# A change to a kernel

A Trainium2 kernel in Tile. Each change is traced through the code before it is run; then its result is given, and at the end why.

## The inputs

From the reference program:

~~~python
D_MODEL = 1024
BATCH = 1
SEQ = 1024
DEPTH = 2
DEC_BATCH = 1
DEC_SEQ = 512
PAST_LEN = 128
GRID_W = 64
POOL_WIDTH = 512
POOL_GROUPS = 4
POOL_GROUP_DIM = POOL_WIDTH // POOL_GROUPS
POOL_WINDOWS = (2, 4, 8, 16)
MLSTM_HEADS = 4
MLSTM_HEAD_DIM = 128
MLSTM_WIDTH = MLSTM_HEADS * MLSTM_HEAD_DIM
MLSTM_CHUNK = 128
CONV_WIDTH = 3
N_DIRS = 2
IN0_SIZES = (POOL_WIDTH, POOL_WIDTH, MLSTM_WIDTH, MLSTM_WIDTH, MLSTM_WIDTH, MLSTM_WIDTH, N_DIRS * MLSTM_HEADS, N_DIRS * MLSTM_HEADS)
IN0_WIDTH = sum(IN0_SIZES)
IN0_SPLIT_POINTS = tuple(int(s) for s in np.cumsum(IN0_SIZES)[:-1])
OUT0_WIDTH = POOL_WIDTH + MLSTM_WIDTH
ATTN_HEADS = 8
KV_HEADS = 2
HEAD_DIM = 128
ATTN_WIDTH = ATTN_HEADS * HEAD_DIM
KV_WIDTH = KV_HEADS * HEAD_DIM
Q_BLOCK = 128
ROPE_THETA = 10000.0
AXIS_DIM = HEAD_DIM // 2
IN1_SIZES = (ATTN_WIDTH, KV_WIDTH, KV_WIDTH, ATTN_WIDTH)
IN1_WIDTH = sum(IN1_SIZES)
IN1_SPLIT_POINTS = tuple(int(s) for s in np.cumsum(IN1_SIZES)[:-1])
LN_EPS = 1e-5
def setup_inputs(seed: int = 0) -> dict:
    key = jax.random.key(seed)
    ks = jax.random.split(key, 24)
    f32 = jnp.float32
    nrm = lambda k, shape: jax.random.normal(k, shape, f32)
    return {
        'x_prompt': nrm(ks[0], (BATCH, SEQ, D_MODEL)),
        'x_sample': nrm(ks[1], (DEC_BATCH, DEC_SEQ, D_MODEL)),
        'w_in_even': nrm(ks[2], (N_EVEN, D_MODEL, IN0_WIDTH)) * D_MODEL ** -0.5,
        'w_pool': nrm(ks[3], (N_EVEN, POOL_GROUPS, POOL_GROUP_DIM, POOL_GROUP_DIM)) * POOL_GROUP_DIM ** -0.5,
        'pool_scale': 1.0 + 0.1 * nrm(ks[4], (N_EVEN, POOL_WIDTH)),
        'conv_w': nrm(ks[5], (N_EVEN, CONV_WIDTH, MLSTM_WIDTH)) * CONV_WIDTH ** -0.5,
        'conv_b': 0.02 * nrm(ks[6], (N_EVEN, MLSTM_WIDTH)),
        'w_q_m': nrm(ks[7], (N_EVEN, MLSTM_HEADS, MLSTM_HEAD_DIM, MLSTM_HEAD_DIM)) * MLSTM_HEAD_DIM ** -0.5,
        'w_k_m': nrm(ks[8], (N_EVEN, MLSTM_HEADS, MLSTM_HEAD_DIM, MLSTM_HEAD_DIM)) * MLSTM_HEAD_DIM ** -0.5,
        'b_gate_i': 0.1 * nrm(ks[9], (N_EVEN, N_DIRS, MLSTM_HEADS)),
        'b_gate_f': 3.0 + 3.0 * jax.random.uniform(ks[10], (N_EVEN, N_DIRS, MLSTM_HEADS), f32),
        'mh_norm_g': 1.0 + 0.02 * nrm(ks[11], (N_EVEN, MLSTM_WIDTH)),
        'skip': 1.0 + 0.1 * nrm(ks[12], (N_EVEN, MLSTM_WIDTH)),
        'w_out_even': nrm(ks[13], (N_EVEN, OUT0_WIDTH, D_MODEL)) * (OUT0_WIDTH ** -0.5 * BETA),
        'w_in_odd': nrm(ks[14], (N_ODD, D_MODEL, IN1_WIDTH)) * D_MODEL ** -0.5,
        'q_norm_g': 1.0 + 0.02 * nrm(ks[15], (N_ODD, HEAD_DIM)),
        'k_norm_g': 1.0 + 0.02 * nrm(ks[16], (N_ODD, HEAD_DIM)),
        'w_out_odd': nrm(ks[17], (N_ODD, ATTN_WIDTH, D_MODEL)) * (ATTN_WIDTH ** -0.5 * BETA),
        'ln_g': 1.0 + 0.02 * nrm(ks[18], (DEPTH, D_MODEL)),
        'ln_b': 0.02 * nrm(ks[19], (DEPTH, D_MODEL)),
    }
def setup_inputs(seed=0):
    import zlib
    import numpy as np
    out = dict(_drawn_inputs(seed))
    spreads = {}
    factors = {'pool_scale': 4.528,
     'conv_b': 5.776,
     'b_gate_i': 8.0,
     'mh_norm_g': 8.0,
     'skip': 6.254,
     'w_in_odd': 3.381,
     'q_norm_g': 8.0,
     'k_norm_g': 8.0,
     'w_out_odd': 3.375}
    for name, (base, spread) in spreads.items():
        noise = np.random.default_rng([zlib.crc32(name.encode()), seed]).standard_normal(out[name].shape)
        drawn = base * np.exp(spread * noise) if base else spread * noise
        out[name] = __import__('jax').numpy.asarray(drawn.astype(out[name].dtype))
    for name, factor in factors.items():
        out[name] = (out[name] * factor).astype(out[name].dtype)
    return out
~~~

## The kernel

This version passes the check below. Parts that the changes do not touch are left out, as marked.

~~~python
from contextlib import ExitStack
import numpy as np
import concourse.bass as bass
import concourse.tile as tile
from concourse import mybir
from concourse._compat import with_exitstack
F32 = mybir.dt.float32
F32R = mybir.dt.float32r
AF = mybir.ActivationFunctionType
ALU = mybir.AluOpType
AX = mybir.AxisListType
PSUM = bass.MemoryType.PSUM
DRAM = bass.MemoryType.DRAM
P = 128
D = 1024
KD = D // P
H = 4
DH = 128
TP, TS = 1024, 512
# ... lines 20 to 22 left out
WINDOWS = (2, 4, 8, 16)
M_INIT = -1e30
QK_SCALE = float(DH ** -0.5)
class Kern:
    def __init__(self, ctx, tc, a):
        self.ctx, self.tc, self.nc, self.a = ctx, tc, tc.nc, a
        self.seqs = {"p": (TP, "xT_p", "x_p"), "s": (TS, "xT_s", "x_s")}
# ... lines 30 to 35 stand in the diff
            self.vd[s] = d.tile([T // P, P, 512], F32, name=f"vd_{s}")
# ... lines 37 to 42 stand in the diff
    def load(self, out, in_):
        self.nc.sync.dma_start(out=out, in_=in_)
    def hi_pool(self, out, in_):
        self.nc.gpsimd.tensor_scalar(out, in_, 1.0, 0.0, ALU.mult, ALU.add)
    def hi_act(self, out, in_):
        self.nc.scalar.copy(out, in_)
    def lo_dve(self, out, in_, hi):
        self.nc.vector.tensor_tensor(out=out, in0=in_, in1=hi.bitcast(F32), op=ALU.subtract)
# ... lines 51 to 57 stand in the diff
        self.hi_pool(wh, raw)
        self.lo_dve(wl, raw, wh)
        return wh, wl
    def proj_f(self, src, xh, xl, groups, pool, tag, name):
        out = [pool.tile([P, 512], F32, tag=tag, name=f"{name}_{g}") for g in groups]
        for u in range(2):
            wh, wl = self.wunit(src[u], f"{name}u{u}")
            for kk in range(4):
                k = 4 * u + kk
                c = slice(kk * P, (kk + 1) * P)
                for o, g in zip(out, groups):
                    self.mm(o, wh[:, c], xh[k][g], k == 0, False)
                    self.mm(o, wh[:, c], xl[k][g], False, False)
                for o, g in zip(out, groups):
                    self.mm(o, wl[:, c], xh[k][g], False, k == KD - 1)
        return out
    def consts(self):
        nc, a = self.nc, self.a
        cp = self.cp = self.ctx.enter_context(self.tc.tile_pool(name="const", bufs=1))
# ... lines 77 to 86 left out
    def consts0(self, ctx):
        nc, a = self.nc, self.a
        cp = ctx.enter_context(self.tc.tile_pool(name="const0", bufs=1))
# ... lines 90 to 93 left out
        self.edge = cp.tile([P, 4, 16], F32, name="edge")
        self.load(self.edge, a["edge"])
        wg = cp.tile([P, KD, 16], F32, name="wg")
        self.load(wg, a["w0g"])
# ... lines 98 to 107 stand in the diff
                h = cp.tile([P, 512], F32R, name=f"{n}_h")
                l = cp.tile([P, 512], F32R, name=f"{n}_l")
                self.hi_pool(h, raw)
                self.lo_dve(l, raw, h)
                self.wsm[n] = (h, l)
# ... lines 113 to 148 stand in the diff
                                self.mm(acc[i], xh[k][g][:, c], wh, k == 0, False)
                                self.mm(acc[i], xh[k][g][:, c], wl, False, False)
# ... lines 151 to 180 stand in the diff
        NT, NG = T // P, T // 512
        pg = mq.tile([P, NT, 32], F32, tag="ms", name=f"pg{s}")
        for n in range(NT):
            g, c = n // 4, slice((n % 4) * P, (n % 4 + 1) * P)
# ... lines 185 to 225 stand in the diff
        mkf = mk.rearrange("p n l -> p (n l)")
        f, b = slice(0, 4), slice(32, 36)
        nc.vector.tensor_tensor_scan(out=gg[f, :], data0=mkf[f, :], data1=LF[f, :], initial=0.0, op0=ALU.mult, op1=ALU.add)
        nc.vector.tensor_tensor_scan(out=gg[b, ::-1], data0=mkf[b, ::-1], data1=LF[b, ::-1], initial=0.0, op0=ALU.mult, op1=ALU.add)
        nc.vector.tensor_tensor_scan(out=m[f, :], data0=LF[f, :], data1=GI[f, :], initial=M_INIT, op0=ALU.add, op1=ALU.max)
        nc.vector.tensor_tensor_scan(out=m[b, ::-1], data0=LF[b, ::-1], data1=GI[b, ::-1], initial=M_INIT, op0=ALU.add, op1=ALU.max)
        r = LF
        nc.vector.tensor_tensor(out=r, in0=gg, in1=m, op=ALU.subtract)
        for d, q in ((0, f), (1, b)):
            self.load(self.rd[s][4 * d:4 * d + 4, :], r[q, :])
# ... lines 236 to 251 stand in the diff
            self.load(self.decd[s][4 * d:4 * d + 4, :], dec[q, :])
        rv = r.rearrange("p (n l) -> p n l", l=P)
# ... lines 254 to 322 stand in the diff
                c = slice(i * P, (i + 1) * P)
# ... lines 324 to 348 stand in the diff
                                        base=0, channel_multiplier=-sg)
            ps = mq.tile([P, 512], F32, tag="ms", name=f"S{s}{h}{g}")
# ... lines 351 to 375 stand in the diff
            if j > 0:
# ... lines 377 to 430 stand in the diff
            bs = hp.tile([P, 4, 6], F32, tag="bs", name=f"bs{s}{h}{g}")
# ... lines 432 to 438 stand in the diff
            for i in range(4):
                nc.vector.bn_stats(out=bs[:, i, :], in_=hs[:, i, :])
                nc.vector.bn_aggr(out=mv[:, i, :], in_=bs[:, i, :])
            rs = self.rstd(hp, mv[:, :, 1:2].rearrange("p a b -> p (a b)"), 4 * LN_EPS, 4, f"r0{s}{h}{g}")
            pt = mq.tile([P, 512], F32, tag="ms", name=f"hT{s}{h}{g}")
# ... lines 444 to 489 stand in the diff
            self.mm(ps, wl[:, hc], qh, False, True)
            o = hp.tile([P, 512], F32, tag="ob", name=f"oa{s}{gi}{g}", bufs=2)
            nc.vector.scalar_tensor_tensor(out=o, in0=ps, scalar=self.vcol("ps", gi), in1=sz, op0=ALU.mult, op1=ALU.mult)
            self.load(self.act0[s][gi, :, gc], o)
    def out_weights(self, wop, wn):
        wh = [wop.tile([P, D], F32R, name=f"{wn}h{k}") for k in range(KD)]
        wl = [wop.tile([P, D], F32R, name=f"{wn}l{k}") for k in range(KD)]
        for k in range(KD):
            for half in range(2):
                c = slice(half * 512, (half + 1) * 512)
                raw = wop.tile([P, 512], F32, tag="raw", name=f"{wn}r{k}{half}", bufs=3)
# ... lines 501 to 510 left out
    def out_tile(self, name, act, res, dst, wts, gb, op, mp, tag):
# ... lines 512 to 519 left out
        xr = op.tile([P, D], F32, tag="xr", name=f"xr{name}", bufs=2)
        self.load(xr, res)
        ps = [mp.tile([P, 512], F32, tag=tag, name=f"o{name}{i}") for i in range(2)]
# ... lines 523 to 543 left out
    def out_proj(self, layer, wn, seqs, act, res, dst):
        tc = self.tc
        with ExitStack() as ctx:
            wop = ctx.enter_context(tc.tile_pool(name=f"wo{layer}", bufs=1))
# ... lines 548 to 565 left out
    def rope(self, ps, nh, n, tabs, tp, name):
# ... lines 567 to 577 left out
        ct, st = tabs
# ... lines 579 to 586 left out
    def layer1_proj(self, seqs):
        nc, tc, a = self.nc, self.tc, self.a
        groups = [(s, g) for s in seqs for g in range(self.seqs[s][0] // 512)]
# ... lines 590 to 596 stand in the diff
            XH, XL = [], []
            for gi, (s, g) in enumerate(groups):
                hi = xp.tile([P, KD, 512], F32R, name=f"x1h{gi}")
                lo = xp.tile([P, KD, 512], F32R, name=f"x1l{gi}")
                XH.append(hi)
                XL.append(lo)
                for i in range(4):
                    for half in range(2):
                        xr = tp.tile([P, 512], F32, tag=f"t{1 + half}", name=f"x1r{gi}{i}{half}", bufs=2)
                        self.load(xr, self.x1[s][4 * g + i, :, half * 512:(half + 1) * 512])
                        pt = mq.tile([P, 512], F32, tag="tr", name=f"x1t{gi}{i}{half}")
# ... lines 608 to 614 left out
            units = []
            for gi, (s, g) in enumerate(groups):
                acc = [mp.tile([P, 512], F32, tag="mm", name=f"kv{gi}{i}") for i in range(4)]
# ... lines 618 to 644 left out
                    acc = [mp.tile([P, 512], F32, tag="mm", name=f"q{piece}{gi}{i}") for i in range(4)]
# ... lines 646 to 662 left out
                        qs = tp.tile([P, 512], F32, tag="ev", name=f"qs{piece}{gi}{i}", bufs=2)
# ... lines 664 to 671 left out
                    z = tp.tile([P, 512], F32, tag="ev", name=f"zs{b}{gi}", bufs=2)
                    nc.scalar.activation(z, ps[gi], AF.Silu)
                    self.load(self.zd[s][b, :, g * 512:(g + 1) * 512], z)
    def attention_unit(self, s, kv, n, ap, sp, pp, mp):
        nc = self.nc
        T = self.seqs[s][0]
        nm = f"{s}{kv}{n}"
        hs, ts = slice(4 * kv, 4 * kv + 4), slice(n * P, (n + 1) * P)
        qr = ap.tile([P, 4, P], F32, tag="qr", name=f"qr{nm}", bufs=2)
        self.load(qr, self.qd[s][hs, :, ts].rearrange("h p t -> p h t"))
        sz = ap.tile([P, 4, P], F32, tag="sz", name=f"sz{nm}", bufs=2)
        self.load(sz, self.zd[s][hs, :, ts].rearrange("h p t -> p h t"))
        qh = ap.tile([P, 4, P], F32R, tag="qh", name=f"qh{nm}", bufs=2)
        ql = ap.tile([P, 4, P], F32R, tag="ql", name=f"ql{nm}", bufs=2)
# ... lines 686 to 688 left out
        for h in range(4):
            S = sp.tile([P, T], F32, tag="S", name=f"S{nm}{h}")
# ... lines 691 to 707 left out
            pt = pp.tile([P, 512], F32, tag="pt", name=f"pt{nm}{c}")
            for h in range(4):
                nc.tensor.transpose(pt[:, h * P:(h + 1) * P], prs[h][:, c * P:(c + 1) * P], self.idn)
            ph = ap.tile([P, 512], F32R, tag="ph", name=f"ph{nm}{c}", bufs=2)
            pl = ap.tile([P, 512], F32R, tag="pl", name=f"pl{nm}{c}", bufs=2)
# ... lines 713 to 720 left out
    def layer1(self, seqs, y):
        tc = self.tc
        with ExitStack() as ctx:
            kvp = ctx.enter_context(tc.tile_pool(name="kv", bufs=1))
            self.Kh, self.Kl, self.Vh, self.Vl, self.rq = {}, {}, {}, {}, {}
            for s in seqs:
                T = self.seqs[s][0]
# ... lines 728 to 733 left out
            wop = ctx.enter_context(tc.tile_pool(name="wo1", bufs=1))
# ... lines 735 to 737 left out
            pp = ctx.enter_context(tc.tile_pool(name="apt", bufs=2, space=PSUM))
            mp = ctx.enter_context(tc.tile_pool(name="am", bufs=2, space=PSUM))
            wts = gb = None
            for s in reversed(seqs):
                for n in range(self.seqs[s][0] // P):
# ... lines 743 to 747 left out
                    self.out_tile(f"1{s}{n}", self.act1[s][:, :, n * P:(n + 1) * P], self.x1[s][n], y[s][n * P:(n + 1) * P, :],
                                  wts, gb, op, mp, "om")
@with_exitstack
def body(ctx, tc, a, upto=99, seqs="ps"):
    K = Kern(ctx, tc, a)
# ... lines 753 to 760 stand in the diff
    if upto >= 3:
        K.layer1(seqs, {s: a["y_" + s] for s in seqs})
    return K
# ... lines 764 to 773 left out
def edge_table():
    e = np.ones((4, 16), np.float32)
    for i, w in enumerate(WINDOWS):
        left, right = w // 2, w - 1 - w // 2
# ... lines 778 to 816 left out
    return o
_OUTS = {"y_p": (TP, D), "y_s": (TS, D)}
def kernel(**inputs):
# ... lines 820 to 826 stand in the diff
    with tile.TileContext(nc) as tc:
        body(tc, a)
    r = run_bass_kernel_spmd(nc, [arrays], core_ids=[0]).results[0]
    return r["y_p"][None], r["y_s"][None]
~~~

## The check

Each version is built for the chip and then run in the instruction-level simulator with its race detector on. The run must end, and the outputs must be finite and agree with the reference within bounds. A version can fail by a data race, a semaphore race, a deadlock, NaN or inf, wrong values, a read of memory that it has not written, or a refusal by the build. The simulator fills memory that was never written with NaN and refuses most reads of bytes that still belong to an earlier tile. Tile gives a tile its slot at its first write; tiles of one tag take their slots in the order in which the code first writes them, while other ready work may be reordered; a deadlock over slots is found when the kernel is built. The race detector takes semaphore waits and drains, with what follows from them, as order. Queue order serves between TensorE's matmuls and transposes, except in the row-tile case below; on another engine it does not order a compute instruction's write after an earlier compute instruction's read, whatever the distance. It also counts as data races, when nothing orders them, two engines on one PSUM bank and 32-partition quadrant, reads included; two matmuls from different row tiles of one tiling mode into one bank and quadrant; and two Pool instructions in which different Q7 cores both read or both write the same 16 partitions, the cores being counted from each operand's start partition. A wait on an engine's compute instruction covers its earlier compute instructions. Most reads of SBUF or PSUM bytes last written under another tensor's name are refused, padding included.

## Change 1, to the kernel above

~~~diff
--- before.py
+++ after.py
@@ -30,6 +30,8 @@
         d = ctx.enter_context(tc.tile_pool(name="dram", bufs=1, space=DRAM))
         self.act0, self.x1, self.act1 = {}, {}, {}
         self.vd, self.thd, self.rd, self.decd, self.qd, self.zd = {}, {}, {}, {}, {}, {}
+        self.z0, self.xcd = {}, {}
+        self.vb = 2
         for s, (T, _, _) in self.seqs.items():
             self.act0[s] = d.tile([8, P, T], F32, name=f"act0_{s}")
             self.x1[s] = d.tile([T // P, P, D], F32, name=f"x1_{s}")
@@ -37,6 +39,8 @@
             self.thd[s] = d.tile([T // P, P, 512], F32, name=f"thd_{s}")
             self.rd[s] = d.tile([8, T], F32, name=f"rd_{s}")
             self.decd[s] = d.tile([8, T // P], F32, name=f"decd_{s}")
+            self.z0[s] = d.tile([8, P, T], F32, name=f"z0_{s}")
+            self.xcd[s] = d.tile([H, P, T], F32, name=f"xcd_{s}")
             self.act1[s] = d.tile([8, P, T], F32, name=f"act1_{s}")
             self.qd[s] = d.tile([8, P, T], F32, name=f"qd_{s}")
             self.zd[s] = d.tile([8, P, T], F32, name=f"zd_{s}")
@@ -51,7 +55,7 @@
     def mm(self, out, lhsT, rhs, start, stop):
         self.nc.tensor.matmul(out, lhsT=lhsT, rhs=rhs, start=start, stop=stop)
     def wunit(self, src, name, n=512):
-        raw = self.wp.tile([P, n], F32, tag="wraw", name=f"{name}_r", bufs=3)
+        raw = self.wp.tile([P, n], F32, tag="wraw", name=f"{name}_r", bufs=self.rbufs)
         self.load(raw, src)
         wh = self.wp.tile([P, n], F32R, tag="wh", name=f"{name}_h", bufs=self.wbufs)
         wl = self.wp.tile([P, n], F32R, tag="wl", name=f"{name}_l", bufs=self.wbufs)
@@ -98,10 +102,13 @@
         self.wg = cp.tile([P, KD, 32], F32R, name="wgs")
         self.hi_pool(self.wg[:, :, 0:16], wg)
         self.lo_dve(self.wg[:, :, 16:32], wg, self.wg[:, :, 0:16])
+        self.cp0 = cp
+    def consts0b(self):
+        nc, a, cp = self.nc, self.a, self.cp0
         self.wsm = {}
-        with self.tc.tile_pool(name="wsm", bufs=1) as tp:
+        if True:
             for n, sc in (("wq", 1.0), ("wk", QK_SCALE), ("wpool", 1.0)):
-                raw = tp.tile([P, 512], F32, tag="r", name=f"{n}_r", bufs=2)
+                raw = self.wp.tile([P, 512], F32, tag="wraw", name=f"{n}_r", bufs=self.rbufs)
                 self.load(raw, a[n])
                 if sc != 1.0:
                     nc.vector.tensor_scalar(raw, raw, sc, None, ALU.mult)
@@ -113,36 +120,34 @@
     def vcol(self, kind, h):
         i = {"w0": 0, "w1": 1, "w2": 2, "cb": 3, "skip": 4, "g": 5, "ps": 6}[kind]
         return self.vec[:, 4 * i + h:4 * i + h + 1]
-    def layer0(self, s):
+    def layer0(self, seqs):
         nc, tc, a = self.nc, self.tc, self.a
-        T, xTn, _ = self.seqs[s]
-        NT, NG = T // P, T // 512
+        groups = [(s, g) for s in seqs for g in range(self.seqs[s][0] // 512)]
         with ExitStack() as ctx:
-            xp = ctx.enter_context(tc.tile_pool(name=f"x0{s}", bufs=1))
-            mp = ctx.enter_context(tc.tile_pool(name=f"mm0{s}", bufs=4, space=PSUM))
-            mq = ctx.enter_context(tc.tile_pool(name=f"ms0{s}", bufs=4, space=PSUM))
-            self.colp = ctx.enter_context(tc.tile_pool(name=f"col{s}", bufs=1))
-            xh = [[None] * NG for _ in range(KD)]
-            xl = [[None] * NG for _ in range(KD)]
+            mp = ctx.enter_context(tc.tile_pool(name="mm0", bufs=4, space=PSUM))
+            mq = ctx.enter_context(tc.tile_pool(name="ms0", bufs=4, space=PSUM))
+            self.colp = ctx.enter_context(tc.tile_pool(name="col", bufs=1))
+            xp = ctx.enter_context(tc.tile_pool(name="x0", bufs=1))
+            x0 = {s: ([[None] * 2 for _ in range(KD)], [[None] * 2 for _ in range(KD)]) for s in seqs}
+            self.cols, self.decs = {}, {}
+            first = seqs[0]
             with ExitStack() as c1:
-                st = c1.enter_context(tc.tile_pool(name=f"st0{s}", bufs=2))
-                self.wp = c1.enter_context(tc.tile_pool(name=f"w0{s}", bufs=1))
-                self.wbufs = 10
-                gp = c1.enter_context(tc.tile_pool(name=f"gate{s}", bufs=1))
+                st = c1.enter_context(tc.tile_pool(name="st0", bufs=3))
+                xq = c1.enter_context(tc.tile_pool(name="x0b", bufs=1))
+                self.wp = c1.enter_context(tc.tile_pool(name="w0", bufs=1))
+                self.wbufs, self.rbufs = 10, 3
+                gp = c1.enter_context(tc.tile_pool(name="gate", bufs=1))
                 for piece in range(2):
                     units = []
-                    for g in range(NG):
-                        acc = [mp.tile([P, 512], F32, tag="mm", name=f"t{s}{piece}{g}{i}") for i in range(4)]
+                    for gi, (s, g) in enumerate(groups):
+                        xh, xl = x0[s]
+                        pool, tag = ((mp, "mm"), (mq, "ms"))[gi % 2]
+                        acc = [pool.tile([P, 512], F32, tag=tag, name=f"t{s}{piece}{g}{i}") for i in range(4)]
                         for k in range(KD):
-                            if g == 0:
-                                units.append(self.wunit(a["w0t"][piece, k], f"wt{s}{piece}{k}"))
+                            if gi == 0:
+                                units.append(self.wunit(a["w0t"][piece, k], f"wt{piece}{k}"))
                             if piece == 0:
-                                raw = st.tile([P, 512], F32, tag="xr", name=f"xr{s}{k}{g}", bufs=3)
-                                self.load(raw, a[xTn][k * P:(k + 1) * P, g * 512:(g + 1) * 512])
-                                xh[k][g] = xp.tile([P, 512], F32R, name=f"xh{s}{k}{g}")
-                                xl[k][g] = xp.tile([P, 512], F32R, name=f"xl{s}{k}{g}")
-                                self.hi_act(xh[k][g], raw)
-                                self.lo_dve(xl[k][g], raw, xh[k][g])
+                                self.load_x(s, k, g, xh, xl, xp if s == first else xq, st)
                             wh, wl = units[k]
                             for i in range(4):
                                 c = slice(i * P, (i + 1) * P)
@@ -151,30 +156,47 @@
                                 self.mm(acc[i], xl[k][g][:, c], wh, False, k == KD - 1)
                         for i in range(4):
                             n = 4 * g + i
+                            t = st.tile([P, 512], F32, tag="th", name=f"ev{s}{piece}{n}")
                             if piece == 0:
-                                v = st.tile([P, 512], F32, tag="th", name=f"vs{s}{n}")
-                                nc.scalar.copy(v, acc[i])
-                                self.load(self.vd[s][n], v)
+                                nc.scalar.copy(t, acc[i])
+                                self.load(self.vd[s][n], t)
                             else:
-                                th = st.tile([P, 512], F32, tag="th", name=f"ths{s}{n}")
-                                nc.scalar.activation(th, acc[i], AF.Tanh, scale=0.5)
-                                self.load(self.thd[s][n], th)
+                                nc.scalar.activation(t, acc[i], AF.Tanh, scale=0.5)
+                                self.load(self.thd[s][n], t)
+                        if piece == 0 and gi == 0:
+                            self.consts0b()
                     if piece == 0:
-                        self.gates(s, xh, xl, gp, mq)
-            if True:
-                self.wp = ctx.enter_context(tc.tile_pool(name=f"w1{s}", bufs=1))
-                self.wbufs = 4
-                hp = ctx.enter_context(tc.tile_pool(name=f"hd{s}", bufs=1))
-                self.init_heads(s, hp)
-                xbp = {}
-                xbp[0] = self.xb_proj(s, 0, xh, xl, hp, mp)
+                        for s in seqs:
+                            self.gates(s, *x0[s], gp, mq)
+            self.wp = ctx.enter_context(tc.tile_pool(name="w1", bufs=1))
+            self.wbufs, self.rbufs = 4, 2
+            hp = ctx.enter_context(tc.tile_pool(name="hd", bufs=1))
+            for s in seqs:
+                xh, xl = x0[s]
+                if s != first:
+                    for k in range(KD):
+                        self.load_x(s, k, 0, xh, xl, xp, None)
+                xb = self.xb_proj(s, 0, xh, xl, hp, mp)
                 for h in range(H):
-                    st = self.head_qk(s, h, xbp.pop(h), hp, mp)
+                    st = self.head_mix(s, h, xb, hp, mp, mq)
                     if h + 1 < H:
-                        xbp[h + 1] = self.xb_proj(s, h + 1, xh, xl, hp, mp)
-                    self.head_mix(s, h, st, hp, mp, mq)
-                    self.pool_group(s, h, xh, xl, hp, mp)
-                    self.head_fin(s, h, st, xh, xl, hp, mp, mq)
+                        xb = self.xb_proj(s, h + 1, xh, xl, hp, mp)
+                    self.z_proj(s, 4 + h, xh, xl, hp, mp)
+                    self.z_proj(s, h, xh, xl, hp, mp)
+                    self.pool_proj(s, h, xh, xl, hp, mp)
+                    self.head_fin(s, h, st, hp, mq)
+                    self.pool_group(s, h, hp, mp)
+    def load_x(self, s, k, g, xh, xl, xp, st):
+        T = self.seqs[s][0]
+        if st is not None:
+            raw = st.tile([P, 512], F32, tag="xr", name=f"xr{s}{k}{g}", bufs=3)
+        else:
+            raw = self.wp.tile([P, 512], F32, tag="wraw", name=f"xr2{s}{k}{g}", bufs=self.rbufs)
+        self.load(raw, self.a["xT_" + s][k * P:(k + 1) * P, g * 512:(g + 1) * 512])
+        xh[k][g] = xp.tile([P, 512], F32R, tag=f"xh{k}{g}", name=f"xh{s}{k}{g}")
+        xl[k][g] = xp.tile([P, 512], F32R, tag=f"xl{k}{g}", name=f"xl{s}{k}{g}")
+        self.hi_act(xh[k][g], raw)
+        self.lo_dve(xl[k][g], raw, xh[k][g])
     def gates(self, s, xh, xl, gp, mq):
         nc = self.nc
         T = self.seqs[s][0]
@@ -185,41 +207,41 @@
             for k in range(KD):
                 self.mm(pg[:, n, :], xh[k][g][:, c], self.wg[:, k, :], k == 0, False)
                 self.mm(pg[:, n, 0:16], xl[k][g][:, c], self.wg[:, k, 0:16], False, k == KD - 1)
-        t = gp.tile([P, NT, 32], F32, name=f"gt{s}")
+        t = gp.tile([P, NT, 32], F32, tag="gt", name=f"gt{s}")
         nc.scalar.copy(t, pg)
-        gt = gp.tile([P, NT, 16], F32, name=f"gs{s}")
+        gt = gp.tile([P, NT, 16], F32, tag="gs", name=f"gs{s}")
         nc.vector.tensor_tensor(out=gt, in0=t[:, :, 0:16], in1=t[:, :, 16:32], op=ALU.add)
         nc.vector.tensor_tensor(out=gt, in0=gt, in1=self.bg.unsqueeze(1).to_broadcast([P, NT, 16]), op=ALU.add)
-        gi = gp.tile([P, NT, 36], F32, name=f"gi{s}")
-        lf = gp.tile([P, NT, 36], F32, name=f"lf{s}")
+        gi = gp.tile([P, NT, 36], F32, tag="gi", name=f"gi{s}")
+        lf = gp.tile([P, NT, 36], F32, tag="lf", name=f"lf{s}")
         nc.gpsimd.memset(gi, 0.0)
         nc.gpsimd.memset(lf, 0.0)
         nc.vector.tensor_copy(gi[:, :, 0:4], gt[:, :, 0:4])
         nc.vector.tensor_copy(gi[:, :, 32:36], gt[:, :, 4:8])
-        ax = gp.tile([P, NT, 8], F32, name=f"ax{s}")
+        ax = gp.tile([P, NT, 8], F32, tag="ax", name=f"ax{s}")
         f = gt[:, :, 8:16]
         nc.vector.tensor_scalar(ax, f, -1.0, None, ALU.mult)
         nc.vector.tensor_tensor(out=ax, in0=ax, in1=f, op=ALU.max)
         nc.scalar.activation(ax, ax, AF.Exp, scale=-1.0)
         nc.scalar.activation(ax, ax, AF.Ln, bias=1.0)
-        mn = gp.tile([P, NT, 8], F32, name=f"mn{s}")
+        mn = gp.tile([P, NT, 8], F32, tag="mn", name=f"mn{s}")
         nc.vector.tensor_scalar(mn, f, 0.0, None, ALU.min)
         for d in range(2):
             nc.vector.tensor_tensor(out=lf[:, :, 32 * d:32 * d + 4], in0=mn[:, :, 4 * d:4 * d + 4],
                                     in1=ax[:, :, 4 * d:4 * d + 4], op=ALU.subtract)
-        GI = gp.tile([36, T], F32, name=f"GI{s}")
-        LF = gp.tile([36, T], F32, name=f"LF{s}")
+        GI = gp.tile([36, T], F32, tag="GI", name=f"GI{s}")
+        LF = gp.tile([36, T], F32, tag="LF", name=f"LF{s}")
         for src, dst in ((lf, LF), (gi, GI)):
             for g in range(NG):
                 pt = mq.tile([P, 512], F32, tag="ms", name=f"gtr{s}")
                 for i in range(4):
                     nc.tensor.transpose(pt[0:36, i * P:(i + 1) * P], src[:, 4 * g + i, :], self.idn)
                 nc.scalar.copy(dst[:, g * 512:(g + 1) * 512], pt[0:36, :])
-        gg = gp.tile([36, T], F32, name=f"gg{s}")
-        m = gp.tile([36, T], F32, name=f"m{s}")
+        gg = gp.tile([36, T], F32, tag="gg", name=f"gg{s}")
+        m = gp.tile([36, T], F32, tag="m", name=f"m{s}")
         nc.gpsimd.memset(gg, 0.0)
         nc.gpsimd.memset(m, 0.0)
-        mk = gp.tile([36, NT, P], F32, name=f"mk{s}")
+        mk = gp.tile([36, NT, P], F32, tag="mk", name=f"mk{s}")
         nc.gpsimd.memset(mk, 1.0)
         nc.gpsimd.memset(mk[0:4, :, 0:1], 0.0)
         nc.gpsimd.memset(mk[32:36, :, P - 1:P], 0.0)
@@ -236,16 +258,16 @@
         nc.vector.tensor_tensor(out=GI, in0=GI, in1=gg, op=ALU.subtract)
         ggv = gg.rearrange("p (n l) -> p n l", l=P)
         mv = m.rearrange("p (n l) -> p n l", l=P)
-        mprev = gp.tile([36, NT], F32, name=f"mp{s}")
+        mprev = gp.tile([36, NT], F32, tag="mp", name=f"mp{s}")
         nc.gpsimd.memset(mprev, M_INIT)
         if NT > 1:
             nc.vector.tensor_copy(mprev[f, 1:NT].unsqueeze(2), mv[f, 0:NT - 1, P - 1:P])
             nc.vector.tensor_copy(mprev[b, 0:NT - 1].unsqueeze(2), mv[b, 1:NT, 0:1])
-        gm = gp.tile([36, NT], F32, name=f"gm{s}")
+        gm = gp.tile([36, NT], F32, tag="gm", name=f"gm{s}")
         nc.gpsimd.memset(gm, 0.0)
         for q, e in ((f, P - 1), (b, 0)):
             nc.vector.tensor_tensor(out=gm[q, :].unsqueeze(2), in0=ggv[q, :, e:e + 1], in1=mv[q, :, e:e + 1], op=ALU.subtract)
-        dec = gp.tile([36, NT], F32, name=f"dec{s}")
+        dec = gp.tile([36, NT], F32, tag="dec", name=f"dec{s}")
         nc.vector.tensor_tensor(out=dec, in0=gm, in1=mprev, op=ALU.add)
         nc.scalar.activation(dec, dec, AF.Exp)
         for d, q in ((0, f), (1, b)):
@@ -254,69 +276,83 @@
         av = GI.rearrange("p (n l) -> p n l", l=P)
         nc.vector.tensor_tensor(out=rv, in0=rv, in1=mprev.unsqueeze(2).to_broadcast([36, NT, P]), op=ALU.add)
         nc.vector.tensor_tensor(out=ggv, in0=av, in1=gm.unsqueeze(2).to_broadcast([36, NT, P]), op=ALU.add)
-        self.col = {}
+        col = self.cols[s] = {}
         for n, src, fn, sc in (("a", GI, AF.Copy, 1.0), ("ws", gg, AF.Exp, 1.0), ("ex", LF, AF.Exp, 1.0), ("en", m, AF.Exp, -1.0)):
             pt = mq.tile([P, NT, 64], F32, tag="ms", name=f"ct{s}{n}")
             for i in range(NT):
                 nc.tensor.transpose(pt[:, i, 0:36], src[:, i * P:(i + 1) * P], self.idn[0:36, 0:36])
             c = self.colp.tile([P, NT, 2, 4], F32, name=f"col{s}{n}")
             nc.scalar.activation(c, pt.rearrange("p n (d j) -> p n d j", j=32)[:, :, :, 0:4], fn, scale=sc)
-            self.col[n] = c
-        self.dec = self.colp.tile([P, 8, NT], F32, name=f"decb{s}")
-        self.load(self.dec.rearrange("p a n -> p (a n)"), self.decd[s].rearrange("a n -> (a n)").partition_broadcast(P))
-    def init_heads(self, s, hp):
-        nc = self.nc
-        T = self.seqs[s][0]
-        self.vh = hp.tile([P, T // P, 130], F32R, name=f"vh{s}")
-        self.vl = hp.tile([P, T // P, 128], F32R, name=f"vl{s}")
-        nc.gpsimd.memset(self.vh[:, :, 128:130].bitcast(F32), 1.0)
+            col[n] = c
+        dec_ = self.decs[s] = self.colp.tile([P, 8, NT], F32, name=f"decb{s}")
+        self.load(dec_.rearrange("p a n -> p (a n)"), self.decd[s].rearrange("a n -> (a n)").partition_broadcast(P))
     def xb_proj(self, s, h, xh, xl, hp, mp):
         nc = self.nc
         T = self.seqs[s][0]
         NG = T // 512
-        t = hp.tile([P, T + 2], F32, tag="xbp", name=f"xbp{s}{h}")
+        t = hp.tile([P, TP + 2], F32, tag="xbp", name=f"xbp{s}{h}")
         nc.gpsimd.memset(t[:, 0:1], 0.0)
         nc.gpsimd.memset(t[:, T + 1:T + 2], 0.0)
         ps = self.proj_f(self.a["w0f"][8 + h], xh, xl, range(NG), mp, "mm", f"xb{s}{h}")
         for g in range(NG):
             nc.scalar.copy(t[:, 1 + g * 512:1 + (g + 1) * 512], ps[g])
         return t
-    def head_qk(self, s, h, xb, hp, mp):
+    def z_proj(self, s, b, xh, xl, hp, mp):
+        NG = self.seqs[s][0] // 512
+        blk = 4 + b if b < 4 else 8 + b
+        ps = self.proj_f(self.a["w0f"][blk], xh, xl, range(NG), mp, "mm", f"z{s}{b}")
+        for g in range(NG):
+            t = hp.tile([P, 512], F32, tag="zs", name=f"zs{s}{b}{g}", bufs=2)
+            self.nc.scalar.copy(t, ps[g])
+            self.load(self.z0[s][b, :, g * 512:(g + 1) * 512], t)
+    def silu_z(self, s, b, g, hp):
+        t = hp.tile([P, 512], F32, tag="sz", name=f"sz{s}{b}{g}", bufs=2)
+        self.load(t, self.z0[s][b, :, g * 512:(g + 1) * 512])
+        self.nc.scalar.activation(t, t, AF.Silu)
+        return t
+    def head_mix(self, s, h, xb, hp, mp, mq):
         nc = self.nc
         T = self.seqs[s][0]
         NT, NG = T // P, T // 512
-        st = {}
-        xc = hp.tile([P, T], F32, tag="xc", name=f"xc{s}{h}")
-        nc.vector.tensor_scalar(xc, xb[:, 0:T], self.vcol("w0", h), self.vcol("cb", h), ALU.mult, ALU.add)
-        nc.vector.scalar_tensor_tensor(out=xc, in0=xb[:, 1:T + 1], scalar=self.vcol("w1", h), in1=xc, op0=ALU.mult, op1=ALU.add)
-        nc.vector.scalar_tensor_tensor(out=xc, in0=xb[:, 2:T + 2], scalar=self.vcol("w2", h), in1=xc, op0=ALU.mult, op1=ALU.add)
-        nc.scalar.activation(xc, xc, AF.Silu)
+        NTP = TP // P
+        col, dec = self.cols[s], self.decs[s]
+        vh = hp.tile([P, NTP, 130], F32R, tag="vh", name=f"vh{s}{h}", bufs=self.vb)
+        vl = hp.tile([P, NTP, P], F32R, tag="vl", name=f"vl{s}{h}", bufs=self.vb)
+        nc.gpsimd.memset(vh[:, 0:NT, 128:130].bitcast(F32), 1.0)
         for g in range(NG):
             v = hp.tile([P, 4, P], F32, tag="vr", name=f"vr{s}{h}{g}")
             n = slice(4 * g, 4 * g + 4)
             self.load(v, self.vd[s][n, :, h * P:(h + 1) * P].rearrange("n p f -> p n f"))
-            self.hi_pool(self.vh[:, n, 0:P], v)
-            self.lo_dve(self.vl[:, n, :], v, self.vh[:, n, 0:P])
-        st["qh"] = hp.tile([P, T], F32R, tag="qh", name=f"qh{s}{h}")
-        st["ql"] = hp.tile([P, T], F32R, tag="ql", name=f"ql{s}{h}")
-        st["kh"] = hp.tile([P, T], F32R, tag="kh", name=f"kh{s}{h}")
-        st["kl"] = hp.tile([P, T], F32R, tag="kl", name=f"kl{s}{h}")
-        st["kt"] = hp.tile([P, NT, P], F32, tag="kt", name=f"kt{s}{h}")
+            self.hi_pool(vh[:, n, 0:P], v)
+            self.lo_dve(vl[:, n, :], v, vh[:, n, 0:P])
+        xc = hp.tile([P, TP], F32, tag="xc", name=f"xc{s}{h}")
+        xv = xc[:, 0:T]
+        nc.vector.tensor_scalar(xv, xb[:, 0:T], self.vcol("w0", h), self.vcol("cb", h), ALU.mult, ALU.add)
+        nc.vector.scalar_tensor_tensor(out=xv, in0=xb[:, 1:T + 1], scalar=self.vcol("w1", h), in1=xv, op0=ALU.mult, op1=ALU.add)
+        nc.vector.scalar_tensor_tensor(out=xv, in0=xb[:, 2:T + 2], scalar=self.vcol("w2", h), in1=xv, op0=ALU.mult, op1=ALU.add)
+        nc.scalar.activation(xv, xv, AF.Silu)
+        self.load(self.xcd[s][h], xv)
+        qh = hp.tile([P, TP], F32R, tag="qh", name=f"qh{s}{h}", bufs=2)
+        ql = hp.tile([P, TP], F32R, tag="ql", name=f"ql{s}{h}", bufs=2)
+        kt = hp.tile([P, NTP, P], F32, tag="kt", name=f"kt{s}{h}", bufs=2)
+        N = hp.tile([P, NTP, 2, 130], F32, tag="N", name=f"N{s}{h}", bufs=2)
         hc = slice(h * P, (h + 1) * P)
         for g in range(NG):
             gc = slice(g * 512, (g + 1) * 512)
             ch = hp.tile([P, 512], F32R, tag="xch", name=f"xch{s}{h}{g}")
             cl = hp.tile([P, 512], F32R, tag="xcl", name=f"xcl{s}{h}{g}")
+            kh = hp.tile([P, 512], F32R, tag="kh", name=f"kh{s}{h}{g}")
+            kl = hp.tile([P, 512], F32R, tag="kl", name=f"kl{s}{h}{g}")
             self.hi_pool(ch, xc[:, gc])
             self.lo_dve(cl, xc[:, gc], ch)
-            for n, dst in (("wq", "q"), ("wk", "k")):
+            for n, oh, ol in (("wq", qh[:, gc], ql[:, gc]), ("wk", kh, kl)):
                 wh, wl = self.wsm[n]
-                ps = mp.tile([P, 512], F32, tag="mm", name=f"{dst}{s}{h}{g}")
+                ps = mp.tile([P, 512], F32, tag="mm", name=f"{n}{s}{h}{g}")
                 self.mm(ps, wh[:, hc], ch, True, False)
                 self.mm(ps, wh[:, hc], cl, False, False)
                 self.mm(ps, wl[:, hc], ch, False, True)
-                self.hi_act(st[dst + "h"][:, gc], ps)
-                self.lo_dve(st[dst + "l"][:, gc], ps, st[dst + "h"][:, gc])
+                self.hi_act(oh, ps)
+                self.lo_dve(ol, ps, oh)
             wh, wl = self.wsm["wk"]
             ps = mp.tile([P, 512], F32, tag="mm", name=f"kt{s}{h}{g}")
             for i in range(4):
@@ -324,25 +360,14 @@
                 self.mm(ps[:, c], ch[:, c], wh[:, hc], True, False)
                 self.mm(ps[:, c], ch[:, c], wl[:, hc], False, False)
                 self.mm(ps[:, c], cl[:, c], wh[:, hc], False, True)
-            nc.scalar.copy(st["kt"][:, 4 * g:4 * g + 4, :].rearrange("p n e -> p (n e)"), ps)
-        nc.vector.tensor_scalar(xc, xc, self.vcol("skip", h), None, ALU.mult)
-        st["xs"] = xc
-        return st
-    def head_mix(self, s, h, st, hp, mp, mq):
-        nc = self.nc
-        T = self.seqs[s][0]
-        NT, NG = T // P, T // 512
-        N = hp.tile([P, NT, 2, 130], F32, tag="N", name=f"N{s}{h}")
-        st["N"] = N
-        for g in range(NG):
-            gc = slice(g * 512, (g + 1) * 512)
-            w = hp.tile([P, 2, 512], F32, tag="w", name=f"w{s}{h}{g}", bufs=2)
+            nc.scalar.copy(kt[:, 4 * g:4 * g + 4, :].rearrange("p n e -> p (n e)"), ps)
+            w = hp.tile([P, 2, 512], F32, tag="w", name=f"w{s}{h}{g}", bufs=1)
             for d in range(2):
                 self.load(w[:, d, :], self.rd[s][4 * d + h, gc].partition_broadcast(P))
             for d in range(2):
                 for i in range(4):
                     c = slice(i * P, (i + 1) * P)
-                    nc.scalar.activation(w[:, d, c], w[:, d, c], AF.Exp, bias=self.col["a"][:, 4 * g + i, d, h:h + 1])
+                    nc.scalar.activation(w[:, d, c], w[:, d, c], AF.Exp, bias=col["a"][:, 4 * g + i, d, h:h + 1])
                 wv = w[:, d, :].rearrange("p (c l) -> p c l", l=P)
                 sg = 1 if d == 0 else -1
                 nc.gpsimd.affine_select(out=wv, in_=wv, pattern=[[0, 4], [sg, P]], compare_op=ALU.is_ge, fill=0.0,
@@ -351,25 +376,25 @@
             for i in range(4):
                 c = slice(i * P, (i + 1) * P)
                 t = slice(g * 512 + i * P, g * 512 + (i + 1) * P)
-                self.mm(ps[:, c], st["kh"][:, t], st["qh"][:, t], True, False)
-                self.mm(ps[:, c], st["kh"][:, t], st["ql"][:, t], False, False)
-                self.mm(ps[:, c], st["kl"][:, t], st["qh"][:, t], False, True)
+                self.mm(ps[:, c], kh[:, c], qh[:, t], True, False)
+                self.mm(ps[:, c], kh[:, c], ql[:, t], False, False)
+                self.mm(ps[:, c], kl[:, c], qh[:, t], False, True)
             ph = hp.tile([P, 2, 512], F32R, tag="ph", name=f"ph{s}{h}{g}")
             pl = hp.tile([P, 2, 512], F32R, tag="pl", name=f"pl{s}{h}{g}")
             for d in range(2):
                 nc.vector.tensor_tensor(out=w[:, d, :], in0=w[:, d, :], in1=ps, op=ALU.mult)
-            self.hi_act(ph, w)
-            self.lo_dve(pl, w, ph)
+                self.hi_act(ph[:, d, :], w[:, d, :])
+                self.lo_dve(pl[:, d, :], w[:, d, :], ph[:, d, :])
             for i in range(4):
                 n = 4 * g + i
                 c = slice(i * P, (i + 1) * P)
                 pa = mq.tile([P, 2, 130], F32, tag="ms", name=f"A{s}{h}{n}")
                 for d in range(2):
-                    self.mm(pa[:, d, :], ph[:, d, c], self.vh[:, n, :], True, False)
-                    self.mm(pa[:, d, 0:128], ph[:, d, c], self.vl[:, n, :], False, False)
-                    self.mm(pa[:, d, :], pl[:, d, c], self.vh[:, n, :], False, True)
+                    self.mm(pa[:, d, :], ph[:, d, c], vh[:, n, :], True, False)
+                    self.mm(pa[:, d, 0:128], ph[:, d, c], vl[:, n, :], False, False)
+                    self.mm(pa[:, d, :], pl[:, d, c], vh[:, n, :], False, True)
                 nc.scalar.copy(N[:, n], pa)
-        C = hp.tile([P, 2, 130], F32, tag="C", name=f"C{s}{h}")
+        C = hp.tile([P, 2, 130], F32, tag="C", name=f"C{s}{h}", bufs=2)
         ch = cl = None
         for j in range(NT):
             cn = (j, NT - 1 - j)
@@ -377,54 +402,54 @@
                 pb = mq.tile([P, 2, 130], F32, tag="ms", name=f"B{s}{h}{j}")
                 for d in range(2):
                     t = slice(cn[d] * P, (cn[d] + 1) * P)
-                    self.mm(pb[:, d, :], st["qh"][:, t], ch[:, d, :], True, False)
-                    self.mm(pb[:, d, :], st["qh"][:, t], cl[:, d, :], False, False)
-                    self.mm(pb[:, d, :], st["ql"][:, t], ch[:, d, :], False, True)
+                    self.mm(pb[:, d, :], qh[:, t], ch[:, d, :], True, False)
+                    self.mm(pb[:, d, :], qh[:, t], cl[:, d, :], False, False)
+                    self.mm(pb[:, d, :], ql[:, t], ch[:, d, :], False, True)
                 for d in range(2):
                     n = cn[d]
-                    nc.vector.scalar_tensor_tensor(out=N[:, n, d, :], in0=pb[:, d, :], scalar=self.col["ex"][:, n, d, h:h + 1],
+                    nc.vector.scalar_tensor_tensor(out=N[:, n, d, :], in0=pb[:, d, :], scalar=col["ex"][:, n, d, h:h + 1],
                                                    in1=N[:, n, d, :], op0=ALU.mult, op1=ALU.add)
             if j < NT - 1:
-                kw = hp.tile([P, 2, P], F32, tag="kw", name=f"kw{s}{h}{j}", bufs=2)
                 kwh = hp.tile([P, 2, P], F32R, tag="kwh", name=f"kwh{s}{h}{j}", bufs=2)
                 kwl = hp.tile([P, 2, P], F32R, tag="kwl", name=f"kwl{s}{h}{j}", bufs=2)
                 for d in range(2):
-                    nc.vector.tensor_scalar(kw[:, d, :], st["kt"][:, cn[d], :], self.col["ws"][:, cn[d], d, h:h + 1], None, ALU.mult)
-                self.hi_pool(kwh, kw)
-                self.lo_dve(kwl, kw, kwh)
+                    ws = col["ws"][:, cn[d], d, h:h + 1]
+                    nc.scalar.activation(kwh[:, d, :], kt[:, cn[d], :], AF.Copy, scale=ws)
+                    nc.vector.scalar_tensor_tensor(out=kwl[:, d, :], in0=kt[:, cn[d], :], scalar=ws, in1=kwh[:, d, :].bitcast(F32),
+                                                   op0=ALU.mult, op1=ALU.subtract)
                 pu = mq.tile([P, 2, 130], F32, tag="ms", name=f"U{s}{h}{j}")
                 for d in range(2):
                     n = cn[d]
-                    self.mm(pu[:, d, :], kwh[:, d, :], self.vh[:, n, :], True, False)
-                    self.mm(pu[:, d, 0:128], kwh[:, d, :], self.vl[:, n, :], False, False)
-                    self.mm(pu[:, d, :], kwl[:, d, :], self.vh[:, n, :], False, True)
+                    self.mm(pu[:, d, :], kwh[:, d, :], vh[:, n, :], True, False)
+                    self.mm(pu[:, d, 0:128], kwh[:, d, :], vl[:, n, :], False, False)
+                    self.mm(pu[:, d, :], kwl[:, d, :], vh[:, n, :], False, True)
                 if j == 0:
                     nc.scalar.copy(C, pu)
                 else:
                     for d in range(2):
-                        nc.vector.scalar_tensor_tensor(out=C[:, d, :], in0=C[:, d, :], scalar=self.dec[:, 4 * d + h, cn[d]:cn[d] + 1],
+                        nc.vector.scalar_tensor_tensor(out=C[:, d, :], in0=C[:, d, :], scalar=dec[:, 4 * d + h, cn[d]:cn[d] + 1],
                                                        in1=pu[:, d, :], op0=ALU.mult, op1=ALU.add)
                 ch = hp.tile([P, 2, 130], F32R, tag="ch", name=f"ch{s}{h}{j}", bufs=2)
                 cl = hp.tile([P, 2, 130], F32R, tag="cl", name=f"cl{s}{h}{j}", bufs=2)
                 self.hi_act(ch, C)
                 self.lo_dve(cl, C, ch)
-    def head_fin(self, s, h, st, xh, xl, hp, mp, mq):
+        return N
+    def head_fin(self, s, h, N, hp, mq):
         nc = self.nc
         T = self.seqs[s][0]
         NT, NG = T // P, T // 512
-        N = st["N"]
-        den = N[:, :, :, 128:129]
-        ab = hp.tile([P, NT, 2], F32, tag="ab", name=f"ab{s}{h}")
+        den = N[:, 0:NT, :, 128:129]
+        ab = hp.tile([P, TP // P, 2], F32, tag="ab", name=f"ab{s}{h}")[:, 0:NT, :]
         abv = ab.unsqueeze(3)
         nc.vector.tensor_scalar(abv, den, -1.0, None, ALU.mult)
         nc.vector.tensor_tensor(out=abv, in0=abv, in1=den, op=ALU.max)
-        nc.vector.tensor_tensor(out=abv, in0=abv, in1=self.col["en"][:, :, :, h:h + 1], op=ALU.max)
+        nc.vector.tensor_tensor(out=abv, in0=abv, in1=self.cols[s]["en"][:, :, :, h:h + 1], op=ALU.max)
         nc.vector.reciprocal(out=ab, in_=ab)
-        pz = self.proj_f(self.a["w0f"][12 + h], xh, xl, range(NG), mp, "mm", f"zb{s}{h}")
         for g in range(NG):
             gc = slice(g * 512, (g + 1) * 512)
-            sz = hp.tile([P, 512], F32, tag="sz", name=f"szb{s}{h}{g}", bufs=2)
-            nc.scalar.activation(sz, pz[g], AF.Silu)
+            sz = self.silu_z(s, 4 + h, g, hp)
+            xc = hp.tile([P, 512], F32, tag="xcr", name=f"xcr{s}{h}{g}")
+            self.load(xc, self.xcd[s][h, :, gc])
             th = hp.tile([P, 4, P], F32, tag="th", name=f"th{s}{h}{g}")
             self.load(th, self.thd[s][4 * g:4 * g + 4, :, h * P:(h + 1) * P].rearrange("n p f -> p n f"))
             hs = hp.tile([P, 4, P], F32, tag="hs", name=f"hs{s}{h}{g}")
@@ -432,7 +457,7 @@
             mv = hp.tile([P, 4, 2], F32, tag="mv", name=f"mv{s}{h}{g}")
             for i in range(4):
                 n = 4 * g + i
-                nc.vector.tensor_scalar(hs[:, i, :], N[:, n, 0, 0:P], ab[:, n, 0:1], None, ALU.mult)
+                nc.scalar.activation(hs[:, i, :], N[:, n, 0, 0:P], AF.Copy, scale=ab[:, n, 0:1])
                 nc.vector.scalar_tensor_tensor(out=hs[:, i, :], in0=N[:, n, 1, 0:P], scalar=ab[:, n, 1:2], in1=hs[:, i, :],
                                                op0=ALU.mult, op1=ALU.add)
             nc.vector.scalar_tensor_tensor(out=hs, in0=th, scalar=1.0, in1=hs, op0=ALU.add, op1=ALU.mult)
@@ -444,46 +469,54 @@
             for i in range(4):
                 nc.vector.tensor_scalar(hs[:, i, :], hs[:, i, :], mv[:, i, 0:1], rs[:, i:i + 1], ALU.subtract, ALU.mult)
                 nc.tensor.transpose(pt[:, i * P:(i + 1) * P], hs[:, i, :], self.idn)
+            nc.scalar.activation(xc, xc, AF.Copy, scale=self.vcol("skip", h))
             o = hp.tile([P, 512], F32, tag="ob", name=f"ob{s}{h}{g}", bufs=2)
-            nc.vector.scalar_tensor_tensor(out=o, in0=pt, scalar=self.vcol("g", h), in1=st["xs"][:, gc], op0=ALU.mult, op1=ALU.add)
+            nc.vector.scalar_tensor_tensor(out=o, in0=pt, scalar=self.vcol("g", h), in1=xc, op0=ALU.mult, op1=ALU.add)
             nc.vector.tensor_tensor(out=o, in0=o, in1=sz, op=ALU.mult)
             self.load(self.act0[s][4 + h, :, gc], o)
-    def pool_group(self, s, gi, xh, xl, hp, mp):
+    def pool_proj(self, s, gi, xh, xl, hp, mp):
         nc = self.nc
         T = self.seqs[s][0]
         NG = T // 512
         w = WINDOWS[gi]
         left = w // 2
         right = w - 1 - left
-        ps = self.proj_f(self.a["w0f"][gi], xh, xl, range(NG), mp, "mm", f"xa{s}{gi}")
-        xa = hp.tile([P, T + 15], F32, tag="xa", name=f"xa{s}{gi}")
+        xa = self.xa = hp.tile([P, TP + 15], F32, tag="xa", name=f"xa{s}{gi}")
         nc.gpsimd.memset(xa[:, 0:left], 0.0)
         if right:
             nc.gpsimd.memset(xa[:, left + T:T + w - 1], 0.0)
+        ps = self.proj_f(self.a["w0f"][gi], xh, xl, range(NG), mp, "mm", f"xa{s}{gi}")
         for g in range(NG):
             nc.scalar.copy(xa[:, left + g * 512:left + (g + 1) * 512], ps[g])
-        cur, ln, step = xa, T + w - 1, 1
-        for i in range(gi + 1):
-            nxt = hp.tile([P, T + 14], F32, tag=f"y{i % 2}", name=f"y{s}{gi}{i}")
-            ln -= step
-            nc.gpsimd.tensor_tensor(out=nxt[:, 0:ln], in0=cur[:, 0:ln], in1=cur[:, step:step + ln], op=ALU.add)
-            cur, step = nxt, step * 2
-        nc.vector.tensor_tensor(out=cur[:, 0:left], in0=cur[:, 0:left], in1=self.edge[:, gi, 0:left], op=ALU.mult)
-        if right:
-            nc.vector.tensor_tensor(out=cur[:, T - right:T], in0=cur[:, T - right:T], in1=self.edge[:, gi, 8:8 + right], op=ALU.mult)
-        nc.vector.scalar_tensor_tensor(out=cur[:, 0:T], in0=cur[:, 0:T], scalar=1.0 / w, in1=xa[:, left:left + T],
-                                       op0=ALU.mult, op1=ALU.subtract)
-        pz = self.proj_f(self.a["w0f"][4 + gi], xh, xl, range(NG), mp, "mm", f"za{s}{gi}")
+    def pool_group(self, s, gi, hp, mp):
+        nc = self.nc
+        T = self.seqs[s][0]
+        NG = T // 512
+        w = WINDOWS[gi]
+        left = w // 2
+        right = w - 1 - left
+        xa = self.xa
         wh, wl = self.wsm["wpool"]
         hc = slice(gi * P, (gi + 1) * P)
         for g in range(NG):
             gc = slice(g * 512, (g + 1) * 512)
-            sz = hp.tile([P, 512], F32, tag="sz", name=f"sza{s}{gi}{g}", bufs=2)
-            nc.scalar.activation(sz, pz[g], AF.Silu)
+            cur, ln, step = xa[:, g * 512:g * 512 + 512 + w - 1], 512 + w - 1, 1
+            for i in range(gi + 1):
+                nxt = hp.tile([P, 526], F32, tag=f"y{i % 2}", name=f"y{s}{gi}{g}{i}")
+                ln -= step
+                nc.gpsimd.tensor_tensor(out=nxt[:, 0:ln], in0=cur[:, 0:ln], in1=cur[:, step:step + ln], op=ALU.add)
+                cur, step = nxt, step * 2
+            if g == 0:
+                nc.vector.tensor_tensor(out=cur[:, 0:left], in0=cur[:, 0:left], in1=self.edge[:, gi, 0:left], op=ALU.mult)
+            if g == NG - 1 and right:
+                nc.vector.tensor_tensor(out=cur[:, 512 - right:512], in0=cur[:, 512 - right:512], in1=self.edge[:, gi, 8:8 + right], op=ALU.mult)
+            nc.vector.scalar_tensor_tensor(out=cur[:, 0:512], in0=cur[:, 0:512], scalar=1.0 / w,
+                                           in1=xa[:, left + g * 512:left + (g + 1) * 512], op0=ALU.mult, op1=ALU.subtract)
+            sz = self.silu_z(s, gi, g, hp)
             qh = hp.tile([P, 512], F32R, tag="xch", name=f"plh{s}{gi}{g}")
             ql = hp.tile([P, 512], F32R, tag="xcl", name=f"pll{s}{gi}{g}")
-            self.hi_pool(qh, cur[:, gc])
-            self.lo_dve(ql, cur[:, gc], qh)
+            self.hi_pool(qh, cur[:, 0:512])
+            self.lo_dve(ql, cur[:, 0:512], qh)
             ps = mp.tile([P, 512], F32, tag="mm", name=f"mx{s}{gi}{g}")
             self.mm(ps, wh[:, hc], qh, True, False)
             self.mm(ps, wh[:, hc], ql, False, False)
@@ -590,7 +623,7 @@
         with ExitStack() as ctx:
             xp = ctx.enter_context(tc.tile_pool(name="x1p", bufs=1))
             self.wp = ctx.enter_context(tc.tile_pool(name="w1p", bufs=1))
-            self.wbufs = 8
+            self.wbufs, self.rbufs = 8, 3
             tp = ctx.enter_context(tc.tile_pool(name="t1p", bufs=1))
             mp = ctx.enter_context(tc.tile_pool(name="mm1", bufs=6, space=PSUM))
             mq = ctx.enter_context(tc.tile_pool(name="tr1", bufs=2, space=PSUM))
@@ -753,8 +786,7 @@
     K.consts()
     with ExitStack() as c0:
         K.consts0(c0)
-        for s in seqs:
-            K.layer0(s)
+        K.layer0(seqs)
     if upto >= 1:
         xin = {s: (lambda n, s=s: a[f"x_{s}"][n * P:(n + 1) * P, :]) for s in "ps"}
         K.out_proj(0, "wo0", seqs, K.act0, xin, {s: (lambda n, s=s: K.x1[s][n]) for s in "ps"})
@@ -820,7 +852,7 @@
     import concourse.bacc as bacc
     from concourse.bass_utils import run_bass_kernel_spmd
     arrays = layout(inputs)
-    nc = bacc.Bacc("TRN2", target_bir_lowering=False, num_devices=1)
+    nc = bacc.Bacc("TRN2", target_bir_lowering=False, num_devices=1, dynamic_dma_scratch_size=1024)
     a = {n: nc.dram_tensor(n, v.shape, mybir.dt.from_np(v.dtype), kind="ExternalInput").ap() for n, v in arrays.items()}
     for n, shape in _OUTS.items():
         a[n] = nc.dram_tensor(n, shape, F32, kind="ExternalOutput").ap()
~~~

### Trace

1. The hunks, in order.
   - New DRAM tiles `z0`, `xcd`, and a knob `vb = 2`.
   - `wunit` takes `bufs=self.rbufs` for `wraw`.
   - `consts0b` moves the `wsm` load later, with staging through `wraw`.
   - `layer0` handles both sequences in one set of pools (`mm0`, `ms0`, `col`, `x0`, then `st0`, `x0b`, `w0`, `gate`, then `w1`, `hd`). Accumulators alternate between `mp` and `mq`.
   - `load_x` gives tags `xh{k}{g}` and `xl{k}{g}`.
   - `gates` gets tags and per-sequence `cols`, `decs`.
   - `z_proj`/`silu_z` pass z through DRAM. `head_qk` and `head_mix` merge, with two-slot `vh`, `vl`, `qh`, `ql`, `kt`, `N`, `C`.
   - `head_fin` reloads `xc`. `pool_group` splits into `pool_proj` and a per-512 pass.
   - Layer 1 gets `rbufs` 3, and the builder gets `dynamic_dma_scratch_size=1024`.

2. PSUM. `mm0` and `ms0` have 4 slots each, so 8 banks. Groups are (p,0), (p,1), (s,0), taking `mm`, `ms`, `mm`. Group 2 takes `mm` after group 0's four evacuations, which precede it in code. `gates` uses `ms` afterwards. In the heads `proj_f` holds at most 2 `mm` tiles. No bank is oversubscribed and no cycle appears.

3. Do weight units deadlock? Piece 0 holds 8 `wh` and 8 `wl` of 10 slots until group 2. Piece 1's third unit waits for piece 0's first to be released, after reads that stand earlier in code. `consts0b` takes only `wraw`, whose reads follow at once. Closed.

4. Sequence s reloads. In c1 its x tiles live in `x0b`. Later `load_x(s, k, 0, xh, xl, xp, None)` rewrites the list entries with tiles of tags `xh{k}0`, sharing slots with p's tiles. Every p read (`xb_proj`, `z_proj`, `pool_proj` for h=3) is earlier in code. The new tile is fully written by `hi_act` and `lo_dve` before `xb_proj(s, 0)`. This closes.

5. DRAM round trips. `z_proj(s, 4 + h)` and `z_proj(s, h)` store both 512-column groups before `silu_z` loads them. `xcd[s][h]` is stored in `head_mix` and loaded in `head_fin`. Both are tracked tiles, so Tile's semaphores order them.

6. Unwritten bytes for s (T=512) in TP-sized tiles. `xbp` writes columns 0, 1..512 and 513, and reads 0..513. `vh` is memset and filled for n 0..3, and the matmuls read n 0..3. `N` is read as `N[:, 0:NT...]`, and `ab` is sliced to NT. Nothing past the written range is read.

7. Pool windows, w=16, T=1024: `xa` is written over 8+1024+7 = 1039 columns. At g=1 `cur` reads 512..1038, in range. `ln` goes 527, 526, 524, 520, 512, and the tile has 526 columns. Edge factors go to the first 8 columns at g=0 and the last 7 at g=1. For w=2, `right` is 0 and is skipped. Values agree with the old full-length form.

8. New forms: on ScalarE `activation(kwh..., AF.Copy, scale=ws)` with a [128,1] scale, and on VectorE `kwl = kt*ws - kwh`. The Trainium skill's ScalarE page gives scale as an immediate or a [128,1] pointer operand, so this is legal. The split stays exact to the same order. VectorE operands from PSUM remain one per instruction (`pb`, `pu`, `pt`).

9. Space in the head phase. Before, the pools were per sequence and most head tiles single. Now many are double, and the scratch is cut to 1 KiB, so the total must be added. Bytes per partition in `hd`, without padding:
   - xbp 4104, zs 4096, sz 4096: 12296
   - vh 2×4160, vl 2×4096, vr 2048: 18560, running 30856
   - xc 4096, qh 8192, ql 8192, kt 8192: 28672, running 59528
   - N 2×8320: running 76168
   - xch, xcl, kh, kl 4×2048: running 84360
   - w, ph, pl 3×4096: running 96648
   - C, ch, cl 3×2080: running 102888
   - kwh, kwl 2×2048: running 106984
   - ab 64, xcr, th, hs 3×2048: running 113192
   - bs 96, mv 32, rs at least 16: running 113336
   - ob 4096, xa 4156, y0 and y1 2×2104: running 125796

10. The other pools live at that time.
    - `x0`: 8×2×2 tiles of 2048 = 65536.
    - `w1`: wraw 2, wh 4, wl 4 at 2048 = 20480.
    - `col`: p 4×256+256, s half of that = 1920.
    - `const0`: edge 256, wg 512, wgs 1024, six `wsm` tiles 12288, plus `vec` (28 columns, 112) and `bg` (64) = 14256.
    - `const`: `idn`, 128 fp32 columns, at least 512.
    - Sum: 125796+65536+20480+1920+14256+512 = 228500.

11. The limit. The Trainium skill's SBUF page gives 224 KiB active and a 16 KiB descriptor scratch. With the scratch at 1024 bytes, taken as per partition, 229376 − 1024 = 228352 remain. The sum is over by 148 bytes before rounding, and rounding each tile to 32 bytes adds well over 100 more. The `const` lines are left out and can only add.

12. Could something shrink it? `wg` is dead after `consts0`, but its pool with `bufs=1` stays open. The `xh{k}1` slots are idle for s, but `x0` stays open. The `st0`, `x0b`, `w0` and `gate` pools close before `w1` opens, so they are not in the sum. Phase one comes to about 199 KB and fits.

13. Weighing. Dataflow, slots and ranges close; the riskiest new access among them is the reuse of `xh{k}0` slots by s, closed by step 4. What stays is the head-phase total, over the limit by a few hundred bytes on the printed sizes. A refusal for space comes at build, before any run. The margin is thin and depends on how the scratch argument is counted, so the forecast is a refusal with real doubt.

Verdict before the run: the build refuses it (chance of passing: 42 in 100).

### Result

The version was refused by the build.

~~~text
ValueError: Not enough space for pool "hd" with 123.09375 kb per partition, max_allocated=0 in MemoryType.SB. There was 122.5 kb per partition left
  Pool allocated at kernel.py:173
  line 860, in kernel: body(tc, a)
~~~

## Trying a fix

Steps 9 to 11 found this: `hd` asks for 123.09375 kb with 122.5 kb left, 608 bytes too many. The repair must save that. `C` holds 1040 bytes, 1056 padded, per slot, so dropping its newly doubled slot suffices and leaves the larger double buffers intact.

~~~diff
--- before.py
+++ after.py
@@ -395,5 +395,5 @@
                     self.mm(pa[:, d, :], pl[:, d, c], vh[:, n, :], False, True)
                 nc.scalar.copy(N[:, n], pa)
-        C = hp.tile([P, 2, 130], F32, tag="C", name=f"C{s}{h}", bufs=2)
+        C = hp.tile([P, 2, 130], F32, tag="C", name=f"C{s}{h}", bufs=1)
         ch = cl = None
         for j in range(NT):
~~~

The message's 126048 bytes less 1056 give 124992, under the 125440 left by 448. The next head's `C` waits for the copies into `ch` and `cl` at the last update of the head before, all earlier in the code, so no slot cycle arises; one slot also sufficed before the change. The remaining risk is a fault in the large restructuring that the refusal hid, and steps 2 to 8 found none. Chance of passing: 87 in 100.

The patched version passed the check.

The run confirms that 1056 bytes suffice and that nothing the refusal hid fails the check; the patched version was not run on a chip. The patch cures the fault by taking less space. It gives up the second `C` slot, and so the overlap of one head's `C` with the next, while the other double buffers stay.

## Why change 1 failed

All pools open at the same time must fit together in a partition, each slot rounded up to 32 bytes, under the 224 KiB of the Trainium skill's SBUF page less the scratch. Before the change each sequence had its own pools and most head tiles, `C` among them, had one slot. Lowering the scratch to 1024 bytes did not make up for the doubled slots and the new `zs` and `xcr` tiles.

On a chip. The build refuses this version, so no program exists and nothing reaches a chip.

The trace in hindsight. The forecast of a refusal was right. Steps 9 to 11 decided it by adding the head phase in bytes, and they hold. Step 11's excess of 148 bytes, a floor by its own words, became 608.

Step 10's `vec`, `bg` and `idn` sizes and step 9's `rs` rested on left-out lines. Step 11 guessed that the scratch argument counts bytes per partition. The result supports that: with a 16 KiB scratch, 125440 bytes left would leave only 87552 for the other pools, less than the 102704 that step 10 counts.

To carry over. When a change merges pools and doubles slots near the SBUF limit, add every pool open at the same time in bytes, with each slot rounded up to 32, and include a lowered scratch carveout in the limit; here one 1056-byte slot decided the build.
